# A change to a kernel

A Trainium2 kernel in raw Bass. Each change is traced through the code before it is run; then its result is given, and at the end why.

## The inputs

From the reference program:

~~~python
D_MODEL = 1024
BATCH = 1
SEQ = 512
DEPTH = 1
EPS = 1e-6
POOL_WINDOWS = (2, 4, 8, 16)
POOL_GROUPS = 4
POOL_WIDTH = D_MODEL // 2
POOL_GROUP_DIM = POOL_WIDTH // POOL_GROUPS
DN_HEADS = 8
DN_HEAD_DIM = 128
DN_WIDTH = DN_HEADS * DN_HEAD_DIM
CONV_WIDTH = 4
CHUNK = 64
PEER_HEADS = 8
N_KEYS = 128
N_EXPERTS = N_KEYS * N_KEYS
PEER_TOPK = 16
PEER_HALF = 128
PEER_QUERY_DIM = 2 * PEER_HALF
PEER_BLOCK = 64
SPLIT_POINTS = (
    POOL_WIDTH,
    POOL_WIDTH + 3 * DN_WIDTH,
    POOL_WIDTH + 4 * DN_WIDTH,
    POOL_WIDTH + 4 * DN_WIDTH + DN_HEADS,
    POOL_WIDTH + 4 * DN_WIDTH + 2 * DN_HEADS,
    POOL_WIDTH + 4 * DN_WIDTH + 2 * DN_HEADS + D_MODEL,
)
IN_COLS = POOL_WIDTH + 4 * DN_WIDTH + 2 * DN_HEADS + 2 * D_MODEL
HEAD_DIM = 64
NSA_HEADS = 8
NSA_KV_HEADS = 2
SWA_HEADS = 8
SWA_KV_HEADS = 2
CMP_BLOCK = 32
CMP_STRIDE = 16
CMP_HIDDEN = 256
SLC_BLOCK = 64
N_SELECT = 16
NSA_WINDOW = 512
SWA_WINDOW = 128
Q_BLOCK = 128
RMS_EPS = 1e-6
NEG = -1e30
def setup_inputs(seed=0):
    out = dict(first_inputs(seed))
    for name, value in second_inputs(seed + 1).items():
        if name != "x":
            out[name + "_2"] = value
    return out
def setup_inputs(seed=0):
    import zlib
    import numpy as np
    out = dict(_drawn_inputs(seed))
    spreads = {}
    factors = {'b_ada_2': 4.03, 'g_post_2': 2.67, 'pe_cmp_k_2': 64.0, 'pe_cmp_v_2': 8.0}
    for name, (base, spread) in spreads.items():
        noise = np.random.default_rng([zlib.crc32(name.encode()), seed]).standard_normal(out[name].shape)
        drawn = base * np.exp(spread * noise) if base else spread * noise
        out[name] = __import__('jax').numpy.asarray(drawn.astype(out[name].dtype))
    for name, factor in factors.items():
        out[name] = (out[name] * factor).astype(out[name].dtype)
    return out
~~~

## The kernel

This version passes the check below. Parts that the changes do not touch are left out, as marked.

~~~python
import numpy as np
import concourse.bass as bass
from concourse import mybir
from contextlib import ExitStack
D = 1024
S = 512
P = 128
KT = D // P
TT = S // P
HEADS = 8
HD = 128
TOPK = 16
RING = 8
EPS = 1e-6
EXPERTS_A = 128
GROUP = 4
BLOCK_T = 64
# ... lines 18 to 36 left out
STREAM = {}
# ... lines 38 to 41 left out
    STREAM[_n] = _at
    _at += _w
N_STREAM = _at
class Steps:
    def __init__(self, sem, names):
        self.sem, self.names = sem, names
    def done(self, rnd, name):
        return rnd * len(self.names) + self.names.index(name) + 1
def program(nc, x_in, stream, params_in, consts_in, keys_in, out):
# ... lines 51 to 56 stand in the diff
            return ctx.enter_context(nc.sbuf_tensor(name, [P, cols], dt))
        def sem(name):
            return ctx.enter_context(nc.semaphore(name))
# ... lines 60 to 62 left out
        acts = sb("acts", 2 * KT * S)
        ring_at = -(-nc.sbuf_base // 32) * 32
        ring = sb("ring", RING * 1024)[:, :].rearrange("p (s n) -> p s n", s=RING)
        RS = sb("rstd", S)
        small = sb("small", 1024)
        work_at = -(-nc.sbuf_base // 32) * 32
        work = sb("work", 31600)
        ps = ctx.enter_context(nc.psum_tensor("ps", [P, 8, 512], f32))
        def const(name):
            a, w = CONST[name]
            return consts[:, a:a + w]
        def param(name):
# ... lines 75 to 80 stand in the diff
            v = base[:, at:at + n]
            if len(dims) == 1:
                return v
            names = "abcd"[:len(dims)]
            return v.rearrange(f"p ({' '.join(names)}) -> p {' '.join(names)}", **dict(zip(names, dims)))
        def over(ap, axis, n):
            v = ap.unsqueeze(axis)
            shape = list(v.shape)
            shape[axis] = n
            return v.broadcast_to(shape)
        XT = view(acts, 0, KT, S)
        XN = view(acts, KT * S, KT, S)
        class Region:
            def __init__(self, base, at=0):
                self.base, self.at = base, at
            def take(self, *dims):
                v = view(self.base, self.at, *dims)
                self.at += int(np.prod(dims))
                return v
        sm = Region(small)
        w32 = sm.take(KT)
        ea, beta, a_in, sp_a, sp_b = sm.take(8), sm.take(TT, 8), sm.take(TT, 8), sm.take(TT, 8), sm.take(TT, 8)
        g_log, gc, egc, nbeg = sm.take(TT, 8), sm.take(TT, 8), sm.take(TT, 8), sm.take(TT, 8)
        mod, g_eff = sm.take(24), sm.take(KT)
# ... lines 105 to 107 left out
        zero_exp, zero_v, zero_w, rtok, RS16 = sm.take(8), sm.take(8), sm.take(8), sm.take(TT), sm.take(16)
# ... lines 109 to 126 left out
        r2 = Region(work)
        QP, keys = r2.take(16, S), r2.take(16, P)
        SC, SC2, CAND, CAND2 = r2.take(2, TT, P), r2.take(TT, P), r2.take(TT, 128), r2.take(TT, 128)
        BITS = r2.take(4, 512)
        CAND_FLAT = CAND.rearrange("p c n -> p (c n)")
        V1, I1, I1F = r2.take(TT, 16, TOPK), r2.take(TT, 16, TOPK), r2.take(TT, 16, TOPK)
        TOP, POS, PF = r2.take(TT, 8, TOPK), r2.take(TT, 8, TOPK), r2.take(2, TT, 8, TOPK)
# ... lines 134 to 159 stand in the diff
        r5 = Region(work)
        QA, ZZ, GT2, KD = r5.take(8, S), r5.take(8, S), r5.take(16, S), r5.take(3, 2, S)
        at2 = r5.at
        SQ1 = view(work, 0, KT, S)
        Z_HI, Z_LO = split_at("delta_hi", work_at, 0, KT, S), split_at("delta_lo", work_at, 24 * S, KT, S)
# ... lines 165 to 174 left out
        w_loaded = [sem(f"w_loaded_{s}") for s in range(RING)]
        tile_done = sem("tile_done")
        bank_free = [sem(f"bank_free_{b}") for b in range(4)]
# ... lines 178 to 203 left out
        sc_done, sc_ready, topk_done, cand_ready = (sem(n) for n in (
# ... lines 205 to 207 left out
        turned, turned_read = sem("turned"), sem("turned_read")
        onehot_a, onehot_b, gated_a = sem("onehot_a"), sem("onehot_b"), sem("gated_a")
        ada_rows, ada_turned = sem("ada_rows"), sem("ada_turned")
        token_mm, gate_out = sem("token_mm"), sem("gate_out")
# ... lines 212 to 218 stand in the diff
        dup_done, xc_ready, cb_ready = sem("dup_done"), sem("xc_ready"), sem("cb_ready")
        v_ready, hid_ready, kv_done, kc_ready = sem("v_ready"), sem("hid_ready"), sem("kv_done"), sem("kc_ready")
# ... lines 221 to 235 left out
        def key_cols(kind, i):
            if kind == "cmp":
                return NC_CMP, 0
# ... lines 239 to 247 stand in the diff
            return v.rearrange("p (a s n) -> p a s n", s=2, n=2 ** level)[:, :, side, :]
        IN_TILES, DN_TILES, IN2_TILES, OUT_TILES = 52, 16, 41, 16
        SPLIT_BEFORE = {STREAM["w_in"]: 0, STREAM["dn_up"]: IN_TILES, STREAM["w_in_2"]: IN_TILES + DN_TILES,
                        STREAM["o_nsa"]: IN_TILES + DN_TILES + IN2_TILES}
# ... lines 252 to 254 left out
        @block.sync
        def _(sp):
# ... lines 257 to 269 stand in the diff
        def _(pool):
            g_ = nc.gpsimd
            count = [0]
            def link(ins):
                count[0] += 1
                ins.then_inc(g_chain, 1)
                pool.wait_ge(g_chain, count[0])
# ... lines 277 to 279 left out
            for g in range(4):
                pool.wait_ge(bank_free[g], 1)
                src = XA[:, g, :]
                for x in range(g + 1):
                    dst = pool_tmp[:, x % 2, :]
# ... lines 285 to 293 left out
            for r in range(HEADS // 2):
# ... lines 295 to 314 left out
                for l in range(1, LEVELS):
                    def lk(p, h, s):
# ... lines 317 to 322 left out
                        g_.tensor_tensor(s.lk, s.df, over(m, 1, TT), ALU.mult).then_inc(dG[p].sem, 1)
# ... lines 324 to 326 left out
            for d in range(KT):
                pool.wait_ge(bank_free[d % 4], (60 + d) // 4 + 1)
                g_.tensor_tensor(XN[:, d, :], GT[:, d, :], GT[:, 8 + d, :], ALU.add).then_inc(merged, 1)
            for h in range(8):
# ... lines 331 to 336 left out
                g_.tensor_tensor(CAND[:, :, 64:112].rearrange("p c (a b) -> p c a b", a=12),
                                 over(a[:, :, 4:16], 3, 4), over(b[:, :, 0:4], 2, 12), ALU.add).then_inc(cand_ready, 1)
            with pool.Fori(0, S // 16) as j:
                for u in range(0, 16, 4):
                    pool.wait_ge(onehot_a, j * 4 + (u // 4 + 1))
                    rows = ONE_A[:, u:u + 4, :]
# ... lines 343 to 355 stand in the diff
                pool.wait_ge(w_done, i * 8 + 8)
                load(i * 2 + 3, 1)
            for m in range(124, 129):
                pool.wait_ge(bank_free[m % 4], m // 4 + 1)
# ... lines 360 to 374 left out
            for d in range(KT):
                pool.wait_ge(bank_free[(137 + d) % 4], (137 + d) // 4 + 1)
                g_.tensor_tensor(XN[:, d, :], GT2[:, d, :], GT2[:, 8 + d, :], ALU.add).then_inc(merged, 1)
            pool.wait_ge(dup_done, 64)
        @block.scalar
        def _(act):
            def link(ins):
                a_count[0] += 1
                ins.then_inc(a_chain, 1)
                act.wait_ge(a_chain, a_count[0])
            a_count = [0]
            def take(m, dst, func):
                return nc.scalar.activation(dst, ps[:, m % 4, :], func)
# ... lines 388 to 530 left out
            for t in range(DN_TILES):
                act.wait_ge(tile_done, nd + t + 1)
# ... lines 533 to 537 left out
                else:
                    d = t - KT
                    act.wait_ge(bank_free[d % 4], (68 + d) // 4 + 1)
# ... lines 541 to 543 left out
            for hz in range(17):
                if hz < 16:
                    act.wait_ge(tile_done, STREAM["query"] + hz + 1)
                    take(76 + hz, QP[:, hz, :], ACT.Copy).then_inc(bank_free[hz % 4], 1)
                if hz:
                    q = hz - 1
                    act.wait_ge(sc_done, q + 1)
                    if q >= 2:
# ... lines 552 to 638 stand in the diff
                act.wait_ge(final_part, k + 1)
                square(k, XT, XN)
            root(3)
            n0 = STREAM["w_in_2"]
# ... lines 643 to 647 left out
            for u in range(16):
                act.wait_ge(tile_done, n0 + u + 1)
                tile_high(n0, u + 2, W_HI2)
                take(92 + u, QA[:, u, :] if u < 8 else ZZ[:, u - 8, :], ACT.Copy if u < 8 else ACT.Silu)\
                    .then_inc(bank_free[u % 4], 1)
            with act.Fori(0, 2) as i:
                for u in range(8):
                    act.wait_ge(tile_done, i * 8 + (n0 + 17 + u))
                    tile_high(n0, 18 + u, W_HI2, i)
                    take(108 + u, GT2[:, ds(i * 8 + u, 1), :].rearrange("p o t -> p (o t)"), ACT.Sigmoid)\
                        .then_inc(bank_free[u % 4], 1)
            for u in range(5):
                act.wait_ge(tile_done, n0 + 33 + u)
# ... lines 661 to 677 left out
            def exps(u):
                kind, h = UNITS[u]
                par = u % 3
# ... lines 681 to 689 left out
            def copies(u):
                kind, h = UNITS[u]
                par = u % 2
# ... lines 693 to 734 left out
        def _(dve):
            v = nc.vector
            count = [0]
            def link(ins):
                count[0] += 1
                ins.then_inc(v_chain, 1)
                dve.wait_ge(v_chain, count[0])
# ... lines 742 to 946 left out
            for q in range(16):
                dve.wait_ge(sc_ready, q + 1)
                top16([SC[:, q % 2, c, :] for c in range(TT)], [SC2[:, c, :] for c in range(TT)],
                      [V1[:, c, q, :] for c in range(TT)], [i1u[:, c, q, :] for c in range(TT)], topk_done)
                if q % 2 == 0 and q:
                    pick(q // 2 - 1)
# ... lines 953 to 958 stand in the diff
            bits = [BITS[:, x, :].bitcast(u32) for x in range(4)]
            for dst, op, n in zip(bits, (ALU.logical_shift_right,) * 2 + (ALU.bitwise_and,) * 2, (4, 2, 12, 3)):
                last = v.tensor_scalar(dst, flat, n, None, op)
            link(last)
# ... lines 963 to 970 left out
            for z in range(2):
                rank = PF[:, z, :, :, :].rearrange("p c h k -> p (c h) k")
                idx = I1F.rearrange("p c (h z) j -> p (c h) z j", z=2)[:, :, z, :]
                for j in range(TOPK):
                    v.scalar_tensor_tensor(PICK[z][:, j, :].rearrange("p (n k) -> p n k", k=TOPK), rank, float(j),
                                           over(idx[:, :, j], 2, TOPK), ALU.is_equal, ALU.mult).then_inc(picked, 1)
            dve.wait_ge(ge_ready, 1)
# ... lines 978 to 1052 stand in the diff
            for k in range(KT):
                v.tensor_scalar(XN[:, k, :], XN[:, k, :], mod[:, k:k + 1], None, ALU.add).then_inc(norm_part, 1)
            n0 = STREAM["w_in_2"]
            for t in range(2):
                tile_low(n0, t, W_HI2)
# ... lines 1058 to 1065 left out
            dve.wait_ge(tile_done, STREAM["v_tok"] + 4)
# ... lines 1067 to 1072 left out
            def scale(u):
                kind, h = UNITS[u]
                par = u % 3
# ... lines 1076 to 1100 left out
            def factors(u):
                kind, h = UNITS[u]
                par = u % 3
# ... lines 1104 to 1157 left out
        def _(pe):
            def mm(o, lhsT, rhs, start=True, stop=True):
                return nc.tensor.matmul(o, lhsT, rhs, start=start, stop=stop, skip_group_check=True)
            def weights(n):
                pe.wait_ge(w_loaded[n % RING], 16 * (n // RING + 1))
                return ring[:, n % RING, :]
# ... lines 1164 to 1169 left out
            def three(o, wh, wl, xh, xl, first, last):
                mm(o, wh, xh, first, False)
                mm(o, wh, xl, False, False)
                return mm(o, wl, xh, False, last)
            def project_split(n0, t, m, j, wh, x, i=None):
# ... lines 1175 to 1178 left out
                for k in range(KT):
                    if i is None:
                        pe.wait_ge(xn_lo, 8 * j + k + 1)
                    ks = slice(k * P, (k + 1) * P)
# ... lines 1183 to 1193 left out
            def project_half_split(n0, t, m, k0):
                s = (n0 + t) % RING
                pe.wait_ge(tile_lo, SPLIT_BEFORE[n0] + t + 1)
                for o in range(2):
                    pe.wait_ge(bank_free[(m + o) % 4], (m + o) // 4)
                    for k in range(4):
                        pe.wait_ge(xn_lo, 8 * X_ATTN + k0 + k + 1)
                        ks = slice(o * 512 + k * P, o * 512 + (k + 1) * P)
# ... lines 1202 to 1215 left out
            n0 = STREAM["w_in"]
# ... lines 1217 to 1228 left out
            for c in range(TT):
                cs = slice(c * P, (c + 1) * P)
                for k in range(KT):
                    ks = slice(k * 16, (k + 1) * 16)
# ... lines 1233 to 1322 left out
            for hz in range(17):
                if hz < 16:
                    project(STREAM["query"] + hz, 76 + hz, XN)
                if hz:
                    q = hz - 1
                    pe.wait_ge(bank_free[(76 + q) % 4], (76 + q) // 4 + 1)
                    if q >= 4:
                        pe.wait_ge(sc_ready, q - 3)
# ... lines 1331 to 1336 stand in the diff
                for j in range(TOPK):
                    pe.wait_ge(picked, z * TOPK + j + 1)
                    for c in range(TT):
# ... lines 1340 to 1406 stand in the diff
            for t in range(5):
                project_split(n0, t, 92 + t, X_IN2, W_HI2, (X_HI2, X_LO))
            with pe.Fori(0, 4) as i:
                for u in range(8):
                    project_split(n0, 5 + u, 97 + u, X_IN2, W_HI2, (X_HI2, X_LO), i)
            for j in range(4):
                t, n = 37 + j, STREAM["v_tok"] + j
                pe.wait_ge(tile_lo, SPLIT_BEFORE[n0] + t + 1)
# ... lines 1415 to 1421 left out
                last.then_inc(tile_done, 1)
# ... lines 1423 to 1446 left out
            def scores(u):
# ... lines 1448 to 1450 left out
                p0, t = 64 * (h % 2), h // 2 + (4 if kind == "swa" else 0)
# ... lines 1452 to 1474 left out
            def values(u):
                kind, h = UNITS[u]
                par, p0, t = u % 2, 64 * (h % 2), h // 2 + (4 if kind == "swa" else 0)
# ... lines 1478 to 1544 left out
    one = {k: v[0] for k, v in a.items()}
# ... lines 1546 to 1548 left out
    experts = [down[0]]
# ... lines 1550 to 1555 left out
    stream = np.concatenate([
        tiles(w[:, 0:4608]), tiles(w[:, 4624:6672]), half_tiles(one["w_pool_up"]), tiles(one["w_dn_up"]),
        tiles(one["w_mix_out"]), tiles(one["peer_w_query"]), tiles(one["w_ada_2"]), *experts,
        tiles(w2[:, 0:512]), tiles(w2[:, 1816:2328]), tiles(w2[:, 1304:1816]), tiles(w2[:, 2584:3096]),
        tiles(w2[:, 3096:5144]), tiles(w2[:, 512:768]), tiles(w2[:, 768:896]), tiles(w2[:, 1024:1152]),
        tiles(w2[:, 2328:2456]),
# ... lines 1562 to 1581 left out
    both = np.stack([one["peer_keys_1"], one["peer_keys_2"]], axis=1)
# ... lines 1583 to 1599 left out
~~~

## The check

Each version is built for the chip and then run in the instruction-level simulator with its race detector on. The run must end, and the outputs must be finite and agree with the reference within bounds. A version can fail by a data race, a semaphore race, a deadlock, NaN or inf, wrong values, a read of memory that it has not written, or a refusal by the build. The simulator fills memory that was never written with NaN and refuses most reads of bytes that still belong to an earlier tile.

## Change 1, to the kernel above

~~~diff
--- before.py
+++ after.py
@@ -51,6 +51,7 @@
     f32, u32 = mybir.dt.float32, mybir.dt.uint32
     ALU, ACT, AX = mybir.AluOpType, mybir.ActivationFunctionType, mybir.AxisListType
     ds = bass.ds
+    hidden_dram = nc.dram_tensor("hidden", [EXPERTS_A, P, S], f32).ap()
     gate_dram = nc.dram_tensor("gate_matrix", [S // BLOCK_T, P, EXPERTS_A, BLOCK_T], f32).ap()
     with ExitStack() as ctx:
         def sb(name, cols, dt=f32):
@@ -75,6 +76,7 @@
             a, w = PARAM[name]
             return params[:, a:a + w]
         ident, ones, upper, iota = (const(n) for n in ("ident", "ones", "upper", "iota"))
+        ADA_PART = (0, 32, 64)
         def view(base, at, *dims):
             n = int(np.prod(dims))
             assert at + n <= base.shape[1], (at, dims)
@@ -134,26 +136,28 @@
         GSUM = r2.take(TT, 8)
         IDENT_H = nc.alloc_sbuf_tensor_at("ident_half", [P, P], mybir.dt.bfloat16, offset=work_at + 4 * r2.at)[:, :]
         r2.take(64)
-        PICK = [nc.alloc_sbuf_tensor_at(f"pick_{z}", [P, TOPK * 512], mybir.dt.bfloat16, offset=work_at + 4 * 4096 * z)[:, :]
+        PICK_AT = r2.at
+        r2.take(8192)
+        PICK = [nc.alloc_sbuf_tensor_at(f"pick_{z}", [P, TOPK * 512], mybir.dt.bfloat16, offset=work_at + 4 * (PICK_AT + 4096 * z))[:, :]
                 .rearrange("p (j n) -> p j n", j=TOPK) for z in range(2)]
         TR = Region(work, 31600 - 1536)
         I1T, I2T, GTT = TR.take(S), TR.take(S), TR.take(S)
-        r3 = Region(work)
-        ONE_A, ONE_B = r3.take(16, P), r3.take(16, P)
-        ADA_PART = (0, 32)
-        ADA_ROWS = view(work, 0, 16 * P)
-        GB = r3.take(2, EXPERTS_A, BLOCK_T)
         def split_at(name, base, at, *dims):
             t = nc.alloc_sbuf_tensor_at(name, [P, int(np.prod(dims))], mybir.dt.float32r, offset=base + 4 * at)
             return view(t, 0, *dims)
-        UH, UL = split_at("up_hi", work_at, 0, GROUP, 1024), split_at("up_lo", work_at, 4096, GROUP, 1024)
-        WH, WL = (split_at("act_hi", work_at, 8192, 2, GROUP, S), split_at("act_lo", work_at, 12288, 2, GROUP, S))
-        GG = view(work, 16384, 2, 8, GROUP, BLOCK_T)
-        XH, XL = split_at("x_hi", work_at, 20480, KT, S), split_at("x_lo", work_at, 24576, KT, S)
-        GE = view(work, 28672, 2, S)
+        XH, XL = split_at("x_hi", work_at, 0, KT, S), split_at("x_lo", work_at, 4096, KT, S)
         DH, DL = split_at("down_hi", acts_at, KT * S, 2, 1024), split_at("down_lo", acts_at, KT * S + 2048, 2, 1024)
+        r3 = Region(work, 8192)
+        ADA_ROWS = view(work, r3.at, 8 * P)
+        ONE_A, ONE_B = r3.take(16, P), r3.take(16, P)
+        GB = r3.take(2, EXPERTS_A, BLOCK_T)
+        GE = r3.take(2, S)
+        UH, UL = split_at("up_hi", work_at, 8192, 4, 1024), split_at("up_lo", work_at, 12288, 4, 1024)
+        WH, WL = split_at("act_hi", work_at, 16384, 4, S), split_at("act_lo", work_at, 18432, 4, S)
+        HD_IN = view(work, 20480, 2, GROUP, S)
+        GG = view(work, 24576, 2, 8, GROUP, BLOCK_T)
         assert SIDE == 48 * S
-        assert max(r2.at, r3.at) <= 31600 - 1536
+        assert r2.at <= 28672 and r3.at <= 31600 - 1536
         X_LO, RING_LO = split_at("xn_lo", acts_at, KT * S, KT, S), split_at("ring_lo", ring_at, 0, RING, 1024)
         X_HI1, W_HI1 = split_at("xn_hi_1", acts_at, 0, KT, S), split_at("w_hi_1", work_at, IN_HI, 2, 1024)
         BA_HI, BA_LO = split_at("ba_hi", work_at, IN_HI + 2048, KT * 16), split_at("ba_lo", work_at, IN_HI + 2176, KT * 16)
@@ -212,7 +216,11 @@
         gate_written = [sem(f"gate_written_{p}") for p in range(2)]
         gate_loaded = [sem(f"gate_loaded_{p}") for p in range(2)]
         gelu_done, w_done, y_done, acc_done = sem("gelu_done"), sem("w_done"), sem("y_done"), sem("acc_done")
-        x_hi, x_lo, split_hi, split_lo, prod_done = (sem(n) for n in ("x_hi", "x_lo", "split_hi", "split_lo", "prod_done"))
+        hidden_stored = [sem(f"hidden_stored_{p}") for p in range(2)]
+        hidden_loaded = [sem(f"hidden_loaded_{p}") for p in range(2)]
+        x_hi, x_lo, prod_done = (sem(n) for n in ("x_hi", "x_lo", "prod_done"))
+        down_hi, down_lo, up_hi, up_lo = (sem(n) for n in ("down_hi", "down_lo", "up_hi", "up_lo"))
+        ada_read = sem("ada_read")
         w_hi = sem("w_hi")
         norm_part, xn_hi, xn_lo = sem("norm_part"), sem("xn_hi"), sem("xn_lo")
         tile_hi, tile_lo, ba_hi, ba_lo = sem("tile_hi"), sem("tile_lo"), sem("ba_hi"), sem("ba_lo")
@@ -239,9 +247,9 @@
             if kind == "swa":
                 return (2 * P, (i - 1) * P) if i else (P, 0)
             return (i + 1) * P, 0
-        SPLIT_U, SPLIT_D = (6, 8, 10, 11), (4, 5, 7, 9)
-        def down_tile(g, e):
-            return STREAM["experts"] + (e if g == 0 else 8 * g - 4 + e)
+        DOWN0, UP0 = STREAM["experts"], STREAM["experts"] + EXPERTS_A
+        def up_bank(d):
+            return 7 - d
         def nth(base, later):
             return base[0] if later is None else later * base[1] + base[0]
         def pair_side(v, level, side):
@@ -257,13 +265,42 @@
             sp.wait_ge(x_part[3], 16)
             for s in range(RING):
                 sp.dma_start(ring[:, s, :], stream[s, :, :]).then_inc(w_loaded[s], 16)
-            loops = (N_STREAM - RING) // RING
-            with sp.Fori(0, loops) as i:
+            e0 = STREAM["experts"]
+            with sp.Fori(0, e0 // RING) as i:
                 for s in range(RING):
                     sp.wait_ge(tile_done, i * RING + (s + 1))
                     sp.dma_start(ring[:, s, :], stream[ds(i * RING + (RING + s), 1), :, :]
                                  .rearrange("o p n -> p (o n)")).then_inc(w_loaded[s], 16)
-            for n in range(RING * (loops + 1), N_STREAM):
+            def store_hidden(s, p):
+                sp.wait_ge(gelu_done, p * RING + (s + 1))
+                sp.dma_start(hidden_dram[ds(p * RING + s, 1), :, :].rearrange("o p t -> p (o t)"), GE[:, s % 2, :])\
+                    .then_inc(hidden_stored[s % 2], 16)
+            with sp.Fori(0, 15) as p:
+                for s in range(RING):
+                    sp.wait_ge(tile_done, p * RING + (DOWN0 + s + 1))
+                    sp.dma_start(ring[:, s, :], stream[ds(p * 16 + (e0 + 16 + s - (4 if s < 4 else 0)), 1), :, :]
+                                 .rearrange("o p n -> p (o n)")).then_inc(w_loaded[s], 16)
+                    store_hidden(s, p)
+            for s in range(RING):
+                sp.wait_ge(tile_done, DOWN0 + 120 + s + 1)
+                sp.dma_start(ring[:, s, :], stream[e0 + 8 + s + (0 if s < 4 else 4), :, :]).then_inc(w_loaded[s], 16)
+                store_hidden(s, 15)
+            with sp.Fori(0, 14) as p:
+                for s in range(RING):
+                    sp.wait_ge(tile_done, p * RING + (UP0 + s + 1))
+                    sp.dma_start(ring[:, s, :], stream[ds(p * 16 + (e0 + 24 + s + (0 if s < 4 else 4)), 1), :, :]
+                                 .rearrange("o p n -> p (o n)")).then_inc(w_loaded[s], 16)
+            for s in range(RING):
+                sp.wait_ge(tile_done, UP0 + 112 + s + 1)
+                sp.dma_start(ring[:, s, :], stream[e0 + 248 + s, :, :]).then_inc(w_loaded[s], 16)
+            n0 = STREAM["w_in_2"]
+            loops = (N_STREAM - n0) // RING
+            with sp.Fori(0, loops) as i:
+                for s in range(RING):
+                    sp.wait_ge(tile_done, i * RING + (n0 - RING + s + 1))
+                    sp.dma_start(ring[:, s, :], stream[ds(i * RING + (n0 + s), 1), :, :]
+                                 .rearrange("o p n -> p (o n)")).then_inc(w_loaded[s], 16)
+            for n in range(n0 + RING * loops, N_STREAM):
                 sp.wait_ge(tile_done, n - RING + 1)
                 sp.dma_start(ring[:, n % RING, :], stream[n, :, :]).then_inc(w_loaded[n % RING], 16)
         @block.gpsimd
@@ -343,13 +380,18 @@
                     g_.tensor_tensor(rows, rows, over(GTT[:, ds(j * 16 + u, 4)], 2, P), ALU.mult)\
                         .then_inc(gated_a, 1)
             def load(g, par):
+                pool.dma_start(HD_IN[:, par, :, :], hidden_dram[ds(g * GROUP, GROUP), :, :].rearrange("e p t -> p e t"))\
+                    .then_inc(hidden_loaded[par], 16)
                 pool.dma_start(GG[:, par, :, :, :].rearrange("p c e t -> p c (e t)"),
                                gate_dram[:, :, ds(g * GROUP, GROUP), :].rearrange("c p e t -> p c (e t)"))\
                     .then_inc(gate_loaded[par], 16)
             for par in range(2):
                 pool.wait_ge(gate_written[par], 16 * (S // BLOCK_T // 2) + 16)
+                pool.wait_ge(hidden_stored[par], 16 * 4)
             load(0, 0)
             load(1, 1)
+            for par in range(2):
+                pool.wait_ge(hidden_stored[par], 16 * 64)
             with pool.Fori(0, 15) as i:
                 pool.wait_ge(w_done, i * 8 + 4)
                 load(i * 2 + 2, 0)
@@ -552,87 +594,87 @@
                         act.wait_ge(topk_done, q - 1)
                     nc.scalar.activation(SC[:, q % 2, :, :].rearrange("p c t -> p (c t)"), ps[:, 4 + q % 4, :],
                                          ACT.Copy).then_inc(sc_ready, 1)
+                    if q < KT:
+                        nc.scalar.activation(XH[:, q, :], XN[:, q, :], ACT.Copy).then_inc(x_hi, 1)
+            nc.scalar.activation(zero_exp[:, 0:1], ea[:, 0:1], ACT.Copy).then_inc(gate_out, 4)
+            nc.scalar.activation(zero_exp[:, 1:2], ea[:, 0:1], ACT.Copy).then_inc(gate_written[0], 16)
+            nc.scalar.activation(zero_exp[:, 2:3], ea[:, 0:1], ACT.Copy).then_inc(gate_written[1], 16)
+            def high_down(a, i=None):
+                act.wait_ge(w_loaded[a % RING], nth((16 * ((DOWN0 + a) // RING + 1), 32), i))
+                if a >= 2:
+                    act.wait_ge(tile_done, nth((DOWN0 + a - 1, 16), i))
+                nc.scalar.activation(DH[:, a % 2, :], ring[:, a % RING, :], ACT.Copy).then_inc(down_hi, 1)
+            def gelu(a, i=None):
+                act.wait_ge(tile_done, nth((DOWN0 + a + 1, 16), i))
+                if a >= 2:
+                    act.wait_ge(hidden_stored[a % 2], nth((16 * (a // 2), 128), i))
+                nc.scalar.activation(GE[:, a % 2, :], ps[:, a % 2, :], ACT.Gelu).then_inc(gelu_done, 1)
+            def high_up(b, i=None):
+                act.wait_ge(w_loaded[b % RING], nth((16 * ((UP0 + b) // RING + 1), 16), i))
+                if b >= 4:
+                    act.wait_ge(tile_done, nth((UP0 + b - 3, 8), i))
+                nc.scalar.activation(UH[:, b % 4, :], ring[:, b % RING, :], ACT.Copy).then_inc(up_hi, 1)
+            def high_act(b, i=None):
+                act.wait_ge(prod_done, nth((b + 1, 8), i))
+                nc.scalar.activation(WH[:, b % 4, :], HD_IN[:, b // GROUP % 2, b % GROUP, :], ACT.Copy).then_inc(w_hi, 1)
+            act.wait_ge(x_lo, KT)
+            for a in range(2):
+                high_down(a)
             act.wait_ge(gd_ready, 1)
             nc.scalar.activation(TOP.rearrange("p c h k -> p (c h k)"), view(CAND_FLAT, 0, 512), ACT.Exp)\
                 .then_inc(ge_ready, 1)
-            nc.scalar.activation(zero_exp[:, 0:1], ea[:, 0:1], ACT.Copy).then_inc(gate_out, 4)
-            nc.scalar.activation(zero_exp[:, 1:2], ea[:, 0:1], ACT.Copy).then_inc(gate_written[0], 16)
-            nc.scalar.activation(zero_exp[:, 2:3], ea[:, 0:1], ACT.Copy).then_inc(gate_written[1], 16)
-            for n, dst in enumerate((I1T, I2T, GTT)):
-                act.wait_ge(turned, n + 1)
-                nc.scalar.activation(dst, ps[:, 4 + n, :], ACT.Copy).then_inc(turned_read, 1)
-            nc.scalar.activation(XH.rearrange("p k t -> p (k t)"), view(acts, KT * S, KT * S), ACT.Copy)\
-                .then_inc(x_hi, 1)
-            with act.Fori(0, S // BLOCK_T // 2) as cc:
+            act.wait_ge(tile_done, STREAM["ada"] + 24)
+            for p0 in ADA_PART:
+                last = nc.scalar.activation(ADA_ROWS[p0:p0 + 1, :],
+                                            ps[p0:p0 + 1, 2:4, :].rearrange("p b n -> p (b n)"), ACT.Copy)
+            last.then_inc(ada_rows, 1)
+            for a in range(8):
+                high_down(a + 2)
+                gelu(a)
+                for n, dst in enumerate((I1T, I2T, GTT)):
+                    if a == (1, 1, 2)[n]:
+                        act.wait_ge(turned, n + 1)
+                        nc.scalar.activation(dst, ps[:, 4 + n, :], ACT.Copy).then_inc(turned_read, 1)
+            with act.Fori(0, 4) as i:
                 for par in range(2):
-                    act.wait_ge(gate_written[par], cc * 16 + 16)
-                    with act.Fori(0, BLOCK_T // 16) as j:
-                        for q in range(4):
-                            act.wait_ge(token_mm, cc * (32 * 4) + j * 16 + (par * 64 + 4 * (q + 1) + 16))
-                            nc.scalar.activation(
-                                GB[:, par, :, ds(j * 16 + 4 * q, 4)],
-                                ps[:, 4 + q, :].rearrange("p (t i) -> p i t", t=4), ACT.Copy)\
+                    act.wait_ge(gate_written[par], i * 16 + 16)
+                    for x in range(8):
+                        high_down(8 + 8 * par + x + 2, i)
+                        gelu(8 + 8 * par + x, i)
+                        for u in (0, 4):
+                            t = 8 * x + u
+                            act.wait_ge(token_mm, i * 128 + (par * 64 + t + 4 + 16))
+                            nc.scalar.activation(GB[:, par, :, t:t + 4],
+                                                 ps[:, 4 + t // 4 % 4, :].rearrange("p (t i) -> p i t", t=4), ACT.Copy)\
                                 .then_inc(gate_out, 1)
-                    act.wait_ge(gate_out, cc * 32 + (16 * (par + 1) + 4))
-                    act.dma_start(gate_dram[ds(cc * 2 + par, 1), :, :, :].rearrange("o p i t -> p (o i t)"),
+                    act.wait_ge(gate_out, i * 32 + (16 * (par + 1) + 4))
+                    act.dma_start(gate_dram[ds(i * 2 + par, 1), :, :, :].rearrange("o p i t -> p (o i t)"),
                                   GB[:, par, :, :].rearrange("p i t -> p (i t)")).then_inc(gate_written[par], 16)
-            act.wait_ge(tile_done, STREAM["ada"] + 24)
-            for p0, n in zip(ADA_PART, (16, 8)):
-                last = nc.scalar.activation(ADA_ROWS[p0:p0 + 1, 0:n * P],
-                                            ps[p0:p0 + 1, 0:n // 4, :].rearrange("p b n -> p (b n)"), ACT.Copy)
-            last.then_inc(ada_rows, 1)
-            act.wait_ge(x_lo, 1)
-            e0 = STREAM["experts"]
-            def high(n, dst, freed, i):
-                act.wait_ge(w_loaded[n % RING], nth((16 * (n // RING + 1), 32), i))
-                if freed is not None:
-                    act.wait_ge(tile_done, nth((freed + 1, 16), i))
-                nc.scalar.activation(dst, ring[:, n % RING, :], ACT.Copy).then_inc(split_hi, 1)
-            def high_down(g, e, i=None):
-                n = down_tile(g, e)
-                freed = n - 2 if e >= 2 else (down_tile(g - 1, e + 2) if g else None)
-                high(n, DH[:, e % 2, :], freed, i)
-            def high_up(g, e, i=None):
-                n = e0 + 8 * g + 8 + e if g < 31 else e0 + 252 + e
-                high(n, UH[:, e, :], n - 8 if 0 < g < 31 else (n - 4 if g == 31 else None), i)
-            def acts_of(g, e, i=None):
-                act.wait_ge(tile_done, nth((down_tile(g, e) + 1, 16), i))
-                if g or e >= 2:
-                    act.wait_ge(w_done, nth((4 * g + e - 1, 8), i))
-                nc.scalar.activation(GE[:, e % 2, :], ps[:, e % 2, :], ACT.Gelu).then_inc(gelu_done, 1)
-                if g == 0 and e == 0:
-                    for par in range(2):
-                        act.wait_ge(gate_written[par], 16 * (S // BLOCK_T // 2) + 16)
-                act.wait_ge(prod_done, nth((4 * g + e + 1, 8), i))
-                nc.scalar.activation(WH[:, g % 2, e, :], GE[:, e % 2, :], ACT.Copy).then_inc(w_hi, 1)
-            def step(g, i=None):
-                for e in range(GROUP):
-                    high_up(g, e, i)
-                    if e < 2:
-                        high_down(g + 1, e + 2, i)
-                    acts_of(g + 1, e, i)
-                if g < 30:
-                    for e in range(2):
-                        high_down(g + 2, e, i)
-            for e in range(2):
-                high_down(0, e)
-            for e in range(GROUP):
-                if e < 2:
-                    high_down(0, e + 2)
-                acts_of(0, e)
-            for e in range(2):
-                high_down(1, e)
-            act.wait_ge(ada_turned, 1)
-            step(0)
-            step(1)
-            with act.Fori(1, 15) as i:
-                for g in range(2, 4):
-                    step(g, i - 1)
-            step(30)
-            for e in range(GROUP):
-                high_up(31, e)
+            with act.Fori(0, 3) as i:
+                for a in range(72, 88):
+                    high_down(a + 2, i)
+                    gelu(a, i)
+            for par in range(2):
+                act.wait_ge(gate_written[par], 16 * (S // BLOCK_T // 2) + 16)
+            for a in range(120, 128):
+                if a + 2 < EXPERTS_A:
+                    high_down(a + 2)
+                gelu(a)
+                if a >= 124:
+                    high_up(a - 124)
+                    high_act(a - 124)
+            for b in range(4, 12):
+                high_up(b)
+                high_act(b)
+            with act.Fori(0, 14) as i:
+                for b in range(12, 20):
+                    high_up(b, i)
+                    high_act(b, i)
+            for b in range(124, 128):
+                high_up(b)
+                high_act(b)
             for d in range(KT):
-                act.wait_ge(acc_done, 8 * 32 + d + 1)
+                act.wait_ge(acc_done, 8 + d + 1)
                 square(d, XT, XN)
             root(2)
             for k in range(KT):
@@ -953,6 +995,15 @@
             pick(7)
             dve.wait_ge(cand_used, 8)
             dve.wait_ge(topk_done, 16)
+            def low_down(a, i=None):
+                dve.wait_ge(down_hi, nth((a + 1, 16), i))
+                v.tensor_tensor(DL[:, a % 2, :], ring[:, a % RING, :], DH[:, a % 2, :].bitcast(f32), ALU.subtract)\
+                    .then_inc(down_lo, 1)
+            dve.wait_ge(x_hi, KT)
+            for k in range(KT):
+                v.tensor_tensor(XL[:, k, :], XN[:, k, :], XH[:, k, :].bitcast(f32), ALU.subtract).then_inc(x_lo, 1)
+            for a in range(2):
+                low_down(a)
             v.tensor_copy(IDENT_H, ident).then_inc(ident_half, 1)
             link(v.tensor_copy(I1F, i1u))
             flat = posu.rearrange("p c h k -> p (c h k)")
@@ -978,75 +1029,68 @@
             link(v.tensor_reduce(GSUM, TOP, AX.X, ALU.add))
             link(v.reciprocal(GSUM, GSUM))
             v.tensor_tensor(TOP, TOP, over(GSUM, 3, TOPK), ALU.mult).then_inc(gate_ready, 1)
+            low_down(2)
+            dve.wait_ge(ada_turned, 1)
+            for bank, a, b in ((2, 0, 16), (3, 16, 24)):
+                last = v.tensor_tensor(mod[:, a:b], ps[:, bank, a:b], param("b_ada")[:, a:b], ALU.add)
+            last.then_inc(ada_read, 1)
+            dve.wait_ge(ada_read, 1)
+            v.scalar_tensor_tensor(g_eff, mod[:, 8:16], 1.0, param("g_pre"), ALU.add, ALU.mult)
+            for a in range(3, 10):
+                low_down(a)
             dve.wait_ge(turned_read, 3)
-            with dve.Fori(0, S // 16) as j:
-                for u in range(0, 16, 4):
-                    dve.wait_ge(token_mm, j * 16 + (u + 4))
-                    for one, key, ready in ((ONE_A, I1T, onehot_a), (ONE_B, I2T, onehot_b)):
-                        v.tensor_tensor(one[:, u:u + 4, :], over(iota, 1, 4), over(key[:, ds(j * 16 + u, 4)], 2, P),
-                                        ALU.is_equal).then_inc(ready, 1)
-            e0 = STREAM["experts"]
-            def low(index, n, hi, lo, i):
-                dve.wait_ge(split_hi, nth((index + 1, 16), i))
-                v.tensor_tensor(lo, ring[:, n % RING, :], hi.bitcast(f32), ALU.subtract).then_inc(split_lo, 1)
-            def low_down(g, e, i=None):
-                n = down_tile(g, e)
-                low(e if g == 0 else 8 * (g - 1) + SPLIT_D[e], n, DH[:, e % 2, :], DL[:, e % 2, :], i)
-            def low_up(g, e, i=None):
-                n = e0 + 8 * g + 8 + e if g < 31 else e0 + 252 + e
-                low(8 * g + SPLIT_U[e] if g < 31 else 252 + e, n, UH[:, e, :], UL[:, e, :], i)
-            def weigh(g, e, i=None):
-                if e == 0:
+            with dve.Fori(0, 4) as i:
+                for x in range(16):
+                    for u in (0, 4):
+                        t, slot = 8 * x + u, 8 * (x % 2) + u
+                        dve.wait_ge(token_mm, i * 128 + (t + 4))
+                        for one, key, ready in ((ONE_A, I1T, onehot_a), (ONE_B, I2T, onehot_b)):
+                            v.tensor_tensor(one[:, slot:slot + 4, :], over(iota, 1, 4), over(key[:, ds(i * 128 + t, 4)], 2, P),
+                                            ALU.is_equal).then_inc(ready, 1)
+                    low_down(8 + x + 2, i)
+            with dve.Fori(0, 3) as i:
+                for a in range(72, 88):
+                    low_down(a + 2, i)
+            def product(b, i=None):
+                g = b // GROUP
+                if b % GROUP == 0:
+                    dve.wait_ge(hidden_loaded[g % 2], nth((16 * (g // 2 + 1), 16), i))
                     dve.wait_ge(gate_loaded[g % 2], nth((16 * (g // 2 + 1), 16), i))
-                dve.wait_ge(gelu_done, nth((4 * g + e + 1, 8), i))
-                ge = GE[:, e % 2, :]
-                v.tensor_tensor(ge.rearrange("p (c t) -> p c t", t=BLOCK_T), ge.rearrange("p (c t) -> p c t", t=BLOCK_T),
-                                GG[:, g % 2, :, e, :], ALU.mult).then_inc(prod_done, 1)
-                dve.wait_ge(w_hi, nth((4 * g + e + 1, 8), i))
-                v.tensor_tensor(WL[:, g % 2, e, :], ge, WH[:, g % 2, e, :].bitcast(f32), ALU.subtract)\
-                    .then_inc(w_done, 1)
-            def accumulate(g, i=None):
-                n = e0 + 8 * g + 8 if g < 31 else e0 + 252
-                for d in range(KT):
-                    if d < KT - 1:
-                        dve.wait_ge(y_done, nth((7 * g + d + 1, 14), i))
-                    else:
-                        dve.wait_ge(tile_done, nth((n + 4, 16), i))
-                    dve.wait_ge(acc_done, nth((8 * g + d + 1, 16), i))
-                    v.tensor_tensor(XT[:, d, :], XT[:, d, :], ps[:, 2 + d % 4, :], ALU.add).then_inc(acc_done, 1)
-            def step(g, i=None):
-                for e in range(GROUP):
-                    low_up(g, e, i)
-                    if e < 2:
-                        low_down(g + 1, e + 2, i)
-                    weigh(g + 1, e, i)
-                if g < 30:
-                    for e in range(2):
-                        low_down(g + 2, e, i)
-                accumulate(g, i)
-            dve.wait_ge(x_hi, 1)
-            v.tensor_tensor(XL, XN, XH.bitcast(f32), ALU.subtract).then_inc(x_lo, 1)
-            for e in range(2):
-                low_down(0, e)
-            for e in range(GROUP):
-                if e < 2:
-                    low_down(0, e + 2)
-                weigh(0, e)
-            for e in range(2):
-                low_down(1, e)
-            dve.wait_ge(ada_turned, 1)
-            for bank, a, b in ((6, 0, 16), (7, 16, 24)):
-                last = v.tensor_tensor(mod[:, a:b], ps[:, bank, a:b], param("b_ada")[:, a:b], ALU.add)
-            link(last)
-            link(v.scalar_tensor_tensor(g_eff, mod[:, 8:16], 1.0, param("g_pre"), ALU.add, ALU.mult))
-            with dve.Fori(0, 15) as i:
-                for g in range(2):
-                    step(g, i)
-            step(30)
-            for e in range(GROUP):
-                low_up(31, e)
-            accumulate(31)
-            dve.wait_ge(acc_done, 8 * 32 + 8)
+                h = HD_IN[:, g % 2, b % GROUP, :].rearrange("p (c t) -> p c t", t=BLOCK_T)
+                v.tensor_tensor(h, h, GG[:, g % 2, :, b % GROUP, :], ALU.mult).then_inc(prod_done, 1)
+            def low_up(b, i=None):
+                dve.wait_ge(up_hi, nth((b + 1, 8), i))
+                v.tensor_tensor(UL[:, b % 4, :], ring[:, b % RING, :], UH[:, b % 4, :].bitcast(f32), ALU.subtract)\
+                    .then_inc(up_lo, 1)
+            def low_act(b, i=None):
+                dve.wait_ge(w_hi, nth((b + 1, 8), i))
+                v.tensor_tensor(WL[:, b % 4, :], HD_IN[:, b // GROUP % 2, b % GROUP, :], WH[:, b % 4, :].bitcast(f32),
+                                ALU.subtract).then_inc(w_done, 1)
+            for par in range(2):
+                dve.wait_ge(gate_written[par], 16 * (S // BLOCK_T // 2) + 16)
+            for a in range(120, 128):
+                if a + 2 < EXPERTS_A:
+                    low_down(a + 2)
+                if a >= 124:
+                    for step in (product, low_up, low_act):
+                        step(a - 124)
+            for b in range(4, 12):
+                for step in (product, low_up, low_act):
+                    step(b)
+            with dve.Fori(0, 14) as i:
+                for b in range(12, 20):
+                    for step in (product, low_up, low_act):
+                        step(b, i)
+            for b in range(124, 128):
+                for step in (product, low_up, low_act):
+                    step(b)
+            for d in range(KT):
+                if d < KT - 1:
+                    dve.wait_ge(y_done, d + 1)
+                else:
+                    dve.wait_ge(tile_done, UP0 + EXPERTS_A)
+                v.tensor_tensor(XT[:, d, :], XT[:, d, :], ps[:, up_bank(d), :], ALU.add).then_inc(acc_done, 1)
+            dve.wait_ge(acc_done, 8 + KT)
             norm(2, XT, XT, param("final_norm_w"), final_part)
             dve.wait_ge(final_part, KT)
             link(norm(3, XT, XN, g_eff))
@@ -1331,6 +1375,41 @@
                     for c in range(TT):
                         last = mm(ps[:, 4 + q % 4, c * P:(c + 1) * P], QP[:, q, c * P:(c + 1) * P], keys[:, q, :])
                     last.then_inc(sc_done, 1)
+            for b in range(4):
+                pe.wait_ge(bank_free[b], 23)
+            for t in range(24):
+                w = weights(STREAM["ada"] + t)
+                p0 = ADA_PART[t // 8]
+                for k in range(KT):
+                    last = mm(ps[p0:p0 + 1, 2 + t // 4 % 2, (t % 4) * P:(t % 4 + 1) * P], param("c")[:, k:k + 1],
+                              w[:, k * P:(k + 1) * P], k == 0, k == KT - 1)
+                last.then_inc(tile_done, 1)
+            def hidden(a, i=None):
+                pe.wait_ge(down_lo, nth((a + 1, 16), i))
+                if a >= 2:
+                    pe.wait_ge(gelu_done, nth((a - 1, 16), i))
+                for k in range(KT):
+                    ks = slice(k * P, (k + 1) * P)
+                    last = three(ps[:, a % 2, :], DH[:, a % 2, ks], DL[:, a % 2, ks], XH[:, k, :], XL[:, k, :],
+                                 k == 0, k == KT - 1)
+                last.then_inc(tile_done, 1)
+            def gate_tokens(x, i):
+                for u in range(8):
+                    t, slot = 8 * x + u, 8 * (x % 2) + u
+                    if u % 4 == 0:
+                        pe.wait_ge(gate_out, i * 32 + (t // 4 + 1))
+                        pe.wait_ge(gated_a, i * 32 + (t // 4 + 1))
+                        pe.wait_ge(onehot_b, i * 32 + (t // 4 + 1))
+                    mm(ps[:, 4 + t // 4 % 4, (t % 4) * P:(t % 4 + 1) * P], ONE_B[:, slot, :], ONE_A[:, slot, :])\
+                        .then_inc(token_mm, 1)
+            pe.wait_ge(x_lo, KT)
+            hidden(0)
+            pe.wait_ge(ada_rows, 1)
+            for t in range(24):
+                p0 = ADA_PART[t // 8]
+                last = mm(ps[:, 2 + t // 16, t:t + 1], ADA_ROWS[p0:p0 + 1, (t % 8) * P:(t % 8 + 1) * P], ones[p0:p0 + 1, 0:1])
+            last.then_inc(ada_turned, 1)
+            hidden(1)
             pe.wait_ge(ident_half, 1)
             pe.wait_ge(sc_ready, 16)
             for z, bank in ((0, 4), (1, 5)):
@@ -1340,67 +1419,46 @@
                         last = mm(ps[:, bank, c * P:(c + 1) * P], PICK[z][:, j, c * P:(c + 1) * P], IDENT_H,
                                   j == 0 and c == 0, j == TOPK - 1)
                 last.then_inc(turned, 1)
+            hidden(2)
             pe.wait_ge(gate_ready, 1)
             for c in range(TT):
                 last = nc.tensor.transpose(ps[:, 6, c * P:(c + 1) * P], TOP[:, c, :, :].rearrange("p h k -> p (h k)"), ident)
             last.then_inc(turned, 1)
+            for a in range(3, 8):
+                hidden(a)
             pe.wait_ge(turned_read, 3)
-            def gate_tokens(j):
-                for u in range(16):
-                    if u % 4 == 0:
-                        pe.wait_ge(gate_out, j * 4 + (u // 4 + 1))
-                        pe.wait_ge(gated_a, j * 4 + (u // 4 + 1))
-                        pe.wait_ge(onehot_b, j * 4 + (u // 4 + 1))
-                    mm(ps[:, 4 + u // 4, (u % 4) * P:(u % 4 + 1) * P], ONE_B[:, u, :], ONE_A[:, u, :])\
-                        .then_inc(token_mm, 1)
-            for b in range(4):
-                pe.wait_ge(bank_free[b], 23)
-            for t in range(24):
-                w = weights(STREAM["ada"] + t)
-                p0 = ADA_PART[t // 16]
-                for k in range(KT):
-                    last = mm(ps[p0:p0 + 1, t // 4 % 4, (t % 4) * P:(t % 4 + 1) * P], param("c")[:, k:k + 1],
-                              w[:, k * P:(k + 1) * P], k == 0, k == KT - 1)
+            with pe.Fori(0, 4) as i:
+                for x in range(16):
+                    hidden(8 + x, i)
+                    gate_tokens(x, i)
+            with pe.Fori(0, 3) as i:
+                for a in range(72, 88):
+                    hidden(a, i)
+            for a in range(120, 128):
+                hidden(a)
+            def expert_out(b, i=None):
+                pe.wait_ge(up_lo, nth((b + 1, 8), i))
+                pe.wait_ge(w_done, nth((b + 1, 8), i))
+                for d in range(KT):
+                    if b == 0 and d == KT - 2:
+                        pe.wait_ge(gelu_done, EXPERTS_A - 1)
+                    if b == 0 and d == KT - 1:
+                        pe.wait_ge(gelu_done, EXPERTS_A)
+                    dd = slice(d * P, (d + 1) * P)
+                    last = three(ps[:, up_bank(d), :], UH[:, b % 4, dd], UL[:, b % 4, dd], WH[:, b % 4, :], WL[:, b % 4, :],
+                                 b == 0, b == EXPERTS_A - 1)
+                    if b == EXPERTS_A - 1 and d < KT - 1:
+                        last.then_inc(y_done, 1)
                 last.then_inc(tile_done, 1)
-                gate_tokens(t)
-            with pe.Fori(24, S // 16) as j:
-                gate_tokens(j)
-            def hidden(g, i=None):
-                for e in range(GROUP):
-                    pe.wait_ge(split_lo, nth((8 * (g - 1) + SPLIT_D[e] + 1 if g else e + 1, 16), i))
-                    if g or e >= 2:
-                        pe.wait_ge(gelu_done, nth((4 * g + e - 1, 8), i))
-                    for k in range(KT):
-                        ks = slice(k * P, (k + 1) * P)
-                        last = three(ps[:, e % 2, :], DH[:, e % 2, ks], DL[:, e % 2, ks], XH[:, k, :], XL[:, k, :],
-                                     k == 0, k == KT - 1)
-                    last.then_inc(tile_done, 1)
-            def expert_out(g, i=None):
-                pe.wait_ge(split_lo, nth((8 * g + SPLIT_U[3] + 1 if g < 31 else 256, 16), i))
-                pe.wait_ge(w_done, nth((4 * g + 4, 8), i))
-                for d in range(KT):
-                    pe.wait_ge(acc_done, nth((8 * g + d + 5, 16), i))
-                    dd = slice(d * P, (d + 1) * P)
-                    for e in range(GROUP):
-                        last = three(ps[:, 2 + d % 4, :], UH[:, e, dd], UL[:, e, dd], WH[:, g % 2, e, :],
-                                     WL[:, g % 2, e, :], e == 0, e == GROUP - 1)
-                        if d == KT - 1:
-                            last.then_inc(tile_done, 1)
-                    if d < KT - 1:
-                        last.then_inc(y_done, 1)
-            hidden(0)
-            pe.wait_ge(ada_rows, 1)
-            for t in range(24):
-                p0 = ADA_PART[t // 16]
-                last = mm(ps[:, 6 + t // 16, t:t + 1], ADA_ROWS[p0:p0 + 1, (t % 16) * P:(t % 16 + 1) * P], ones[p0:p0 + 1, 0:1])
-            last.then_inc(ada_turned, 1)
-            with pe.Fori(0, 15) as i:
-                for g in range(2):
-                    hidden(g + 1, i)
-                    expert_out(g, i)
-            hidden(31)
-            expert_out(30)
-            expert_out(31)
+            pe.wait_ge(ada_read, 1)
+            pe.wait_ge(gate_out, S // 4 + 4)
+            for b in range(8):
+                expert_out(b)
+            with pe.Fori(0, 14) as i:
+                for b in range(8, 16):
+                    expert_out(b, i)
+            for b in range(120, 128):
+                expert_out(b)
             for j in (2, 3):
                 sum_squares(j, XN)
             n0 = STREAM["w_in_2"]
~~~

### Trace

1. The hunks, in order.
 - `hidden_dram` [128, P, S] is new. `ADA_PART` becomes (0, 32, 64).
 - Work layout: `PICK_AT`; XH/XL at 0/4096; ADA_ROWS and ONE_A at 8192, ONE_B, GB, GE; UH/UL 8192/12288; WH/WL 16384/18432; HD_IN 20480; GG 24576.
 - Semaphores `hidden_stored`, `hidden_loaded`, `down_*`, `up_*`, `ada_read` are new. `up_bank(d) = 7 - d`.
 - SP: a reordered stream, plus hidden stores.
 - Pool: `load` also fetches HD_IN.
 - Act, DVE and PE: all down tiles first (banks 0, 1), the ada work on banks 2, 3, gates on banks 4 to 7, then the up phase accumulating in all eight banks.

2. Layout. In r2, QP and keys end at 10240, SC/SC2/CAND/CAND2 at 12800, BITS at 14848, V1/I1/I1F at 17920, TOP/POS/PF at 19968, GSUM at 20000, IDENT_H at 20064, and PICK at 28256, within 28672. In r3: 8192 + 4096 = 12288, GB ends at 28672, GE at 29696, within 30064. Both asserts hold. The work tensor itself does not grow.

3. Does XH overwrite a live QP? XH[q] is QP[q]. Act writes it after `act.wait_ge(sc_done, q + 1)`, so the score matmuls have read it. XL[k] is QP[8+k]; DVE writes it after `x_hi` 8 and after `sc_ready` 16, which follows `sc_done` 16. DH/DL lie on XN; Act waits `x_lo` KT before `high_down(0)`, and its own query takes waited on the last query tile. Closed.

4. Does the stream order agree with the old placement? The old down group g stood at 8g-4+e (group 0 at e) and up group g at 8g+8+e (group 31 at 252).
 - From the tile groups, e0 = 52+4+16+16+24 = 112, a multiple of 8. The first loop runs 14 trips and loads stream 8 to 119.
 - Down p=0: s=0 reads 12, s=4 reads 20, which are groups 2 and 3. Down p=14, s=7: 224+16+7 = 247, group 31 e=3.
 - Up first: s=0 reads 8, s=4 reads 16. p=0: 24 and 32. p=13, s=7: 208+24+7+4 = 243, group 29 e=3. The last eight are 248 to 255.
 - The remainder starts at n0 = 368 and waits tile_done 361 first. Each slot's load count stays n//8+1. Closed.

5. The down pipeline. `high_down(a)` waits tile_done DOWN0+a-1, so tile a-2 has been used. `low_down(a)` waits `down_hi` a+1, PE waits `down_lo` a+1 and `gelu_done` a-1. High indices run 0-9, 10-73, 74-121, 122-127, and DVE's are the same. GE reuse waits `hidden_stored[a % 2]` 16*(a//2): a=8 needs 64, and the loop step is 128 per 16 tiles. The next store on that parity is issued only after that wait, so no two share the semaphore in flight.

6. Can the prologue deadlock? DVE's `low_down(0)`, `(1)` need `down_hi` 2, which Act gives before `gd_ready`. `low_down(2)` needs `high_down(2)`, which needs hidden(0), given `down_lo` 1. PE's `hidden(1)` follows `ada_rows`, which Act posts before a=0. Act's wait for turned 1 and 2 at a=1 needs `ident_half`, `sc_ready` 16 and `picked`. `hidden(2)` needs `down_lo` 3, posted after `gate_ready`. No cycle.

7. Gate tokens. Slot 8*(x%2)+u equals t%16, which Pool's unchanged loop uses. The kept +16 in Act's wait implies an earlier 16 on `token_mm`, posted in omitted lines. DVE at t=16 waits 20, hence token 3 done. PE at t=16 waits gate_out 5: the initial 4 plus the first copy, so bank 4 is free. GB reuse waits `gate_written` i*16+16; the total of 80 matches Pool's wait.

8. HD_IN and GG cover parts of GB and old PICK. Pool waits both `gate_written` at 80 and `hidden_stored` 64 each, which covers rows 0 to 7; then 1024 each before groups 2 onward. The refill after `w_done` i*8+4 follows product, high_act and low_act of that group. Closed.

9. Ada. The raw sums go to partitions 0, 32, 64 of banks 2 and 3, after bank_free 23 on each bank. The turning matmuls use `ps[:, 2 + t // 16, t:t + 1]` with `ADA_ROWS[p0:p0 + 1, ...]`. Matmuls t=0-7 (row 0) and t=8-15 (row 32) now share bank 2, where the old code changed bank together with partition. The Trainium skill's PSUM page says that different row tiles must not write one bank at the same time. With K=1 this is a possible bank conflict; whether the simulator marks it is not settled by the code.

10. Up phase buffers. `high_up(b)` waits tile_done UP0+b-3, so expert b-4 has been used; UL and WL inherit this through `up_hi` and `w_hi`, and WH is written by Act after the same wait. UH, UL, WH and WL lie on ONE_A, ONE_B and GB, all finished before Act's 80 waits. `acc_done` starts at 8, and the waits 8+d+1 fit.

11. Up phase banks. `ada_read` frees banks 2 and 3, and `gate_out` S//4+4 = 132 frees 4 to 7. Are banks 0 and 1 free?
 - d=6 gives `up_bank` 7-6 = 1, and PE waits `gelu_done, EXPERTS_A - 1` = 127.
 - d=7 gives bank 0, and PE waits 128.
 - `gelu(a)` reads `ps[:, a % 2, :]`: a=126 reads bank 0 and makes the count 127; a=127 reads bank 1 and makes it 128.
 - So at d=6 PE may write bank 1 with gelu(127) still unfinished. The two waits fit the opposite banks.

12. Does another wait order gelu(127) before that write? `expert_out(0)` waits `up_lo` 1 and `w_done` 1, both posted from work at a=124: Act's high_up(0) and high_act(0) come before gelu(125). `ada_read` and `gate_out` are older. `hidden(127)` waits gelu_done 126. The first wait for 128 comes at d=7, after the bank 1 matmuls. Nothing orders the read of bank 1 with the `start` matmul into it. The first six output blocks take some time on PE, but that is timing, not a semaphore. The Trainium skill's PSUM page gives a TensorE write against a ScalarE read in one bank and quadrant as a collision.

13. Final `accumulate`: `y_done` d+1 for d<7 and tile_done UP0+128 for d=7, matching PE's posts. Sound.

14. Weighing. Layout, stream order, counts and prologue close. The missing order between gelu(127) reading bank 1 and expert_out(0), d=6, writing it exists on every schedule, so a race detector should report it. The row-tile sharing in bank 2 is earlier but only possible, and belongs to the same class. The forecast is a data race on PSUM bank 1.

Verdict before the run: it fails with a data race (chance of passing: 7 in 100).

### Result

The version failed with a data race.

~~~text
PsumBankConflict: PSUM bank conflict (core 0): PE WRITE(ps) and the earlier PE WRITE(ps) both use PSUM bank 2, partitions 0-31, and nothing orders them: the earlier instruction is PE instruction #3239 and engine PE is only synchronized with PE instructions through #3207. PSUM collision: two Tensor Engine matmuls from different row tiles (stationary operands at SBUF partitions 0 and 32, tiling mode 32x128) write the same PSUM bank quadrant (partitions 0-127 and 0-127) without ordering. The PE array runs different row tiles of one tiling mode concurrently; on trn2 this is NRT error 1004 (PSUM_COLLISION) at 4 or more fp32 columns per matmul and silently wrong sums at 1-2 columns.
Prior Instruction I-10733 :  PE Matmult out=[dt.float32@ps_set+1031:[[4096, 128], [1, 1]]] in=[dt.float32@consts_set+128:[[2498, 1], [1, 1]], dt.float32@work_set+9088:[[31600, 1], [1, 128]]] start_tensor_calc=True stop_tensor_calc=True tile_size=(32, 128) tile_position=(0, 0) 
Current Instruction I-10734 :  PE Matmult out=[dt.float32@ps_set+1032:[[4096, 128], [1, 1]]] in=[dt.float32@consts_set+80064:[[2498, 1], [1, 1]], dt.float32@work_set+1019392:[[31600, 1], [1, 128]]] start_tensor_calc=True stop_tensor_calc=True tile_size=(32, 128) tile_position=(32, 0) 
~~~

## Trying a fix

Step 9 found this: row tiles 0 and 32 meet in bank 2 at columns 7 and 8 (+1031, +1032), unordered. A repair must put a completion wait between them. Step 12's twin, bank 1 written at `d == KT - 2` before gelu(127) is done, is mended too.

~~~diff
--- before.py
+++ after.py
@@ -1031,5 +1031,5 @@
             v.tensor_tensor(TOP, TOP, over(GSUM, 3, TOPK), ALU.mult).then_inc(gate_ready, 1)
             low_down(2)
-            dve.wait_ge(ada_turned, 1)
+            dve.wait_ge(ada_turned, 2)
             for bank, a, b in ((2, 0, 16), (3, 16, 24)):
                 last = v.tensor_tensor(mod[:, a:b], ps[:, bank, a:b], param("b_ada")[:, a:b], ALU.add)
@@ -1408,4 +1408,7 @@
             for t in range(24):
                 p0 = ADA_PART[t // 8]
+                if t == 8:
+                    last.then_inc(ada_turned, 1)
+                    pe.wait_ge(ada_turned, 1)
                 last = mm(ps[:, 2 + t // 16, t:t + 1], ADA_ROWS[p0:p0 + 1, (t % 8) * P:(t % 8 + 1) * P], ones[p0:p0 + 1, 0:1])
             last.then_inc(ada_turned, 1)
@@ -1442,6 +1445,4 @@
                 for d in range(KT):
                     if b == 0 and d == KT - 2:
-                        pe.wait_ge(gelu_done, EXPERTS_A - 1)
-                    if b == 0 and d == KT - 1:
                         pe.wait_ge(gelu_done, EXPERTS_A)
                     dd = slice(d * P, (d + 1) * P)
~~~

The matmul of t=7 posts `ada_turned`, and PE waits for it before row tile 32 writes bank 2; DVE then waits for both posts. Row tile 64 has bank 3 alone. The wait for 128 precedes both bank 1 and bank 0, and gelu(127) needs only down-phase work, so no cycle arises. The remaining risk is a use of `ada_turned` in left-out lines, or a later fault that the early stop hid, such as a bank reused after the up phase. Chance of passing: 77 in 100.

The patched version passed the check.

The run confirms that the two mends pass together; neither was run alone, and no chip ran the patched version. It cures the fault, and gives up the overlap of t=7 with t=8 and of d=6 with gelu(127). "must put a completion wait" is too strong: bank 7, once `sc_ready` is 16, could take a row part. "needs only down-phase work" is false: `high_act(2)`, which waits `prod_done` 3, stands before gelu(127).

## Why change 1 failed

The rule, from the message and the Trainium skill's PSUM page: two TensorE writes from different row tiles of one tiling mode must not meet in one bank and quadrant unordered. The old code changed row and bank together at t=16 (`ADA_PART[t // 16]`, bank `6 + t // 16`), which protected these lines.

A chip can be harmed: each matmul writes one fp32 column, a width for which message and page name silently wrong sums.

The trace in hindsight. The forecast named the right class by a wrong cause in first place: step 14 put the reported fault second and forecast "a data race on PSUM bank 1". Step 9 found the real pair but called it a "possible bank conflict" and left open whether the simulator marks it; the message settles that it does. Step 14's "only possible" is false: no wait separates the two matmuls on any schedule.

The second fault, in steps 11 and 12, stands in the printed code, but the failing run stopped before it, so no message shows it. The patched version does not have it: PE waits `gelu_done, EXPERTS_A` at `d == KT - 2`.

To carry over. When a change spreads TensorE operands over more row tiles, list (row tile, tiling mode, output bank and quadrants) for every trip, and require a cure, such as a separate bank, an ordering wait or an explicit drain, wherever two different row tiles of one tiling mode would write one bank and quadrant.
